# A change to a kernel

A Trainium2 kernel in raw Bass. Each change is traced through the code before it is run; then its result is given, and at the end why.

## The inputs

From the reference program:

~~~python
D_MODEL = 2048
BATCH = 1
SEQ = 256
DEPTH = 1
HEAD_DIM = 128
N_HEADS_DSA = 8
N_HEADS_MOBA = 8
KV_LATENT = 256
IDX_HEADS = 16
IDX_DIM = 64
DSA_TOPK_MAX = 256
MOBA_BLOCK = 256
MOBA_TOPK_MAX = 3
N_MEM = 256
N_HEADS_MEM = 4
D_FF = -(-8 * D_MODEL // (3 * 256)) * 256
ATTN_Q_BLOCK = 128
MOBA_Q_BLOCK = 64
DSA_WIDTH = N_HEADS_DSA * HEAD_DIM
MOBA_WIDTH = N_HEADS_MOBA * HEAD_DIM
MEM_WIDTH = N_HEADS_MEM * HEAD_DIM
SPLIT_SIZES = (DSA_WIDTH, KV_LATENT, IDX_HEADS * IDX_DIM, IDX_DIM, IDX_HEADS,
               MOBA_WIDTH, MOBA_WIDTH, MOBA_WIDTH, D_MODEL, D_MODEL)
IN_WIDTH = sum(SPLIT_SIZES)
ALPHA = (2.0 * DEPTH) ** 0.25
BETA = (8.0 * DEPTH) ** -0.25
LN_EPS = 1e-5
CHUNK = 64
Q_BLOCK = 128
N_HEADS = 4
BRANCH_W = N_HEADS * HEAD_DIM
N_BRANCH = 3
LEFT_CHUNKS = 8
BAND = (LEFT_CHUNKS + 1) * CHUNK
MAX_REL = 128
N_REL = 2 * MAX_REL + 1
QKVG_COLS = N_BRANCH * 4 * BRANCH_W
IN_COLS = QKVG_COLS + N_HEADS + N_BRANCH * D_MODEL
EPS = 1e-6
NEG = -1e30
def setup_inputs(seed=0):
    out = dict(first_inputs(seed))
    for name, value in second_inputs(seed + 1).items():
        if name != "x":
            out[name + "_2"] = value
    return out
def setup_inputs(seed=0):
    import zlib
    import numpy as np
    out = dict(_drawn_inputs(seed))
    spreads = {}
    factors = {'b_gate': 8.0,
     'kv_norm_g': 8.0,
     'idx_k_norm_g': 8.0,
     'idx_k_norm_b': 8.0,
     'norm_g_2': 7.067,
     'b_f_2': 64.0,
     'b_gate_2': 8.0,
     'qk_norm_g_2': 8.0}
    for name, (base, spread) in spreads.items():
        noise = np.random.default_rng([zlib.crc32(name.encode()), seed]).standard_normal(out[name].shape)
        drawn = base * np.exp(spread * noise) if base else spread * noise
        out[name] = __import__('jax').numpy.asarray(drawn.astype(out[name].dtype))
    for name, factor in factors.items():
        out[name] = (out[name] * factor).astype(out[name].dtype)
    return out
~~~

## The kernel

This version passes the check below. Parts that the changes do not touch are left out, as marked.

~~~python
from contextlib import ExitStack, contextmanager
import concourse.bass as bass
from concourse import mybir
F32 = mybir.dt.float32
F32R = mybir.dt.float32r
ACT = mybir.ActivationFunctionType
ALU = mybir.AluOpType
AX = mybir.AxisListType
ds = bass.ds
P = 128
S = 256
R = S // P
D = 2048
KT = D // P
HD = 128
NB = 512
GK = 2
SLOTS = 4
AHEAD = 2
H_DSA, H_MOBA, H_MEM, H_B2 = 8, 8, 4, 4
LAT, IDX_H, IDX_D = 256, 16, 64
# ... lines 22 to 34 left out
C_QDSA = 0
C_LAT = C_QDSA + H_DSA * HD
C_QIDX = C_LAT + LAT
C_KIDX = C_QIDX + IDX_H * IDX_D
# ... lines 39 to 44 left out
KIDX_W = IDX_D + IDX_H
FIRST_W = LAT + KIDX_W
LN_FILL = (19, 15)
FFN_PARTS = ((0, 4), (4, 4), (8, 3))
G_UV = (1 + 2 + 2 + 4 + 2) * KT // GK
# ... lines 50 to 61 left out
class Counts:
# ... lines 63 to 65 left out
    def value(self, name, back=0):
        fixed = self.base.get(name, 0) + self.local.get(name, 0) - back
        if self.loop_at is None:
            return fixed
        i, key = self.loop_at
        step = self.per.get((key, name), 0)
        assert fixed > 0 or step == 0 or self.per.get("counting"), (key, name, fixed)
        return fixed + i * step if step else fixed
    def next(self, name, n=1):
        self.local[name] = self.local.get(name, 0) + n
        return self.value(name)
    def mark(self, mark, name):
        self.per[("mark", mark)] = self.value(name)
    def at(self, mark):
# ... lines 80 to 98 left out
def two_blocks(nc, a, out, per):
    ctx = ExitStack()
    with ctx:
# ... lines 102 to 104 left out
        def sem(name):
            if name not in sems:
                sems[name] = ctx.enter_context(nc.semaphore("s_" + name))
            return sems[name]
        stage = sb("stage", [P, SLOTS, GK, NB])
        w_hi = sb("w_hi", [P, SLOTS, GK, NB], F32R)
        w_lo = sb("w_lo", [P, SLOTS, GK, NB], F32R)
        x_hi = sb("x_hi", [P, KT, S], F32R)
        x_lo = sb("x_lo", [P, KT, S], F32R)
# ... lines 114 to 126 left out
        v_st = sb("v_st", [P, R, HD])
# ... lines 128 to 150 left out
        (qi_st, relu_s, score, lat_nat, lat_t, kidx2, kidx_t, w_uk_st, bias_d, bias_m, w_idx, kv_g,
         ik_g, ik_b) = shared(
# ... lines 153 to 155 left out
            ("lat_nat", [P, R, LAT], F32),
# ... lines 157 to 159 left out
            ("w_uk_st", [P, LAT], F32),
# ... lines 161 to 163 left out
            ("kv_g", [P, LAT], F32),
# ... lines 165 to 170 left out
        wf = sb("wf", [P, KT, H_B2], F32)
        wf2 = sb("wf2", [P, KT, 2 * H_B2], F32R)
        f_t = sb("f_t", [2 * H_B2, S], F32)
        g_col = sb("g_col", [P, KT], F32)
        sb("pad_small", [P, 1024])
        (qkm_t, vm, qi_t, qd_t, oh, ol, gate_a) = shared(
            ("qkm_t", [P, 2 * H_MOBA, S], F32), ("vm", [P, R, H_MOBA * HD], F32),
            ("qi_t", [P, IDX_H // 2, S], F32), ("qd_t", [P, H_DSA, S], F32),
            ("oh", [P, H_DSA, S], F32R), ("ol", [P, H_DSA, S], F32R), ("gate_a", [P, R, D], F32))
        (_, _, v_dsa) = shared(
            ("pad1", [P, 2 * H_MOBA, S], F32), ("pad2", [P, R, H_MOBA * HD], F32),
            ("v_dsa", [P, R, H_DSA * HD], F32))
        (_, gate_b) = shared(("pad", [P, 3 * 8 * S], F32), ("gate_b", [P, R, D], F32))
        x_res = sb("x_res", [P, R, D])
        (mem_nat, mem_hi, mem_lo, kmem_t, vmem) = shared(
            ("mem_nat", [P, R, D], F32), ("mem_hi", [P, KT, S], F32R), ("mem_lo", [P, KT, S], F32R),
            ("kmem_t", [P, H_MEM, S], F32), ("vmem", [P, R, H_MEM * HD], F32))
# ... lines 188 to 195 left out
        x_in = gate_a
        ps = ctx.enter_context(nc.psum_tensor("b_ps", [P, 8, NB], F32))
        ACC, TP, SC, AUX, PT, OT = 0, 2, 4, 5, 6, 7
        MEM_SC, MEM_PT = (ACC, ACC + 1, SC, AUX), (PT, TP, TP + 1, PT)
        mem_exp = (logits[:, 0, :], logits[:, 1, :], nat[:, 0, :], nat[:, 1, :])
        mem_pt = (probs_t, aux_a, probs_t, aux_a)
        mem_out = [ps[:, bank, 0:S] for bank in (OT, ACC, OT, ACC)]
        ext = nc.dram_tensor("rel_ext", [H_B2, 2 * S - 1], F32).ap()
        block = ctx.enter_context(nc.Block())
# ... lines 205 to 211 stand in the diff
            def group(w, row, col, n=NB):
                slot = c.local.get("g", 0) + (c.base.get("g", 0))
                slot %= SLOTS
                back = c.value("g", SLOTS - 1)
                if some(back):
                    sp.wait_ge(sem("lo_done"), back)
                for at, width_, to in ((col, n, 0),) if n == NB else ((C_LAT, LAT, 0), (C_KIDX, KIDX_W, LAT)):
                    src = w[row:row + GK * P, ds(at, width_)].rearrange("(t p) n -> p t n", p=P)
                    sp.dma_start(stage[:, slot, :, to:to + width_], src).then_inc(sem(f"landed{slot}"), 16)
                c.next("g")
            def blockw(w, row, col, kts=KT, n=NB):
                for j in range(kts // GK):
                    group(w, row + j * GK * P, col, n)
            def blocks(name, w, row, col, count, kts=KT):
                with c.loop(sp, name, count) as i:
                    blockw(w, row, col + i * NB, kts)
            def x_chunk(n):
                cols = slice(n * NB, (n + 1) * NB)
                sp.dma_start(x_in[:, :, cols], a["x"][:, cols].rearrange("(r p) n -> p r n", p=P))\
# ... lines 231 to 245 stand in the diff
                blockw(a["w_in"], 0, C_VM + b * NB)
            for b in range(H_DSA * HD // NB):
                slot = c.value("g") % SLOTS
                sp.wait_ge(sem("lo_done"), c.value("g", SLOTS - 1))
                src = a["w_uv"][b * 4 * LAT:(b + 1) * 4 * LAT, :].rearrange("(h t p) d -> t p h d", p=P, t=GK)
                for t in range(GK):
                    sp.dma_start(stage[:, slot, t, :].rearrange("p (h d) -> p h d", h=4), src[t])\
                      .then_inc(sem(f"landed{slot}"), 16)
                c.next("g")
            for gcol, wo in ((C_GA, a["w_o_dsa"]), (C_GB, a["w_o_moba"])):
                blocks(f"gate{gcol}", a["w_in"], 0, gcol, 4)
                blocks(f"up{gcol}", wo, 0, 0, 4, 8)
            blocks("w_out", a["w_out"], 0, 0, 4)
            for b in range(2):
                blockw(a["w_kv_mem"], 0, b * NB)
            blockw(a["w_q_mem"], 0, 0)
            for b in range(4):
                blockw(a["w_o_mem"], 0, b * NB, 4)
            for f0, nf in FFN_PARTS:
                with c.loop(sp, f"ffn_in{f0}", nf) as i:
                    blockw(a["w_ffn_in"], 0, (i + f0) * NB)
                    blockw(a["w_ffn_in"], 0, (i + f0) * NB + D_FF)
                if nf == 4:
                    blocks(f"ffn_out{f0}", a["w_ffn_out"], f0 * NB, 0, 4, 4 * nf)
                else:
                    with c.loop(sp, f"ffn_out{f0}", 2) as i:
                        for b in range(2):
                            blockw(a["w_ffn_out"], f0 * NB, (i * 2 + b) * NB, 4 * nf)
            for n in range(3):
                for b in range(4):
                    blockw(a["w_in_2"], 0, (4 * n + (0, 1, 3, 2)[b]) * BR_W)
                blocks(f"gate2_{n}", a["w_in_2"], 0, C_G2 + n * D, 4)
                with c.loop(sp, f"up2_{n}", 2) as i:
                    for b in range(2):
                        blockw(a["w_up_2"], n * BR_W, (i * 2 + b) * NB, 4)
            for b in range(4):
                blockw(a["w_out_2"], 0, b * NB)
            assert c.value("g") == N_GROUPS, (c.value("g"), N_GROUPS)
            for b in range(4):
                sp.wait_ge(sem("tile_out1"), c.at(f"final{b}"))
# ... lines 286 to 289 left out
        def _(pool):
            c = Counts("pool", per)
            def load(dst, src, name, **how):
                pool.dma_start(dst, src, **how).then_inc(sem(name), 16)
# ... lines 294 to 316 left out
            for t, (lo, hi) in enumerate(TILE_COLS):
# ... lines 318 to 325 left out
            for t, (lo, hi) in enumerate(((0, S), (S, CW))):
# ... lines 327 to 337 left out
            pool.wait_ge(sem("ext"), 16)
            for edge, at in ((row[:, 0:side], side), (row[:, side + 2 * MAX_REL + 1:], side + 2 * MAX_REL)):
                pool.tensor_copy(edge, row[:, at:at + 1].to_broadcast([H_B2, side])).then_inc(sem("pool_step"), 1)
                pool.wait_ge(sem("pool_step"), c.next("pool_step"))
            load(ext, row, "ext")
            pool.wait_ge(sem("tp_free"), c.at("q_idx"))
            pool.tensor_copy(qi_st[:, :, :], qi_t[:, 0:2, :]).then_inc(sem("qi_staged"), 1)
# ... lines 345 to 347 left out
            with c.loop(pool, "qk_m", 3) as i:
                pool.wait_ge(sem("idx_done"), c.next("idx_done", 4))
                pool.tensor_copy(qi_st[:, :, :], qi_t[:, ds(i * 2 + 2, 2), :]).then_inc(sem("qi_staged"), 1)
            def stage_values(h):
                pool.wait_ge(sem("o_done"), h + 1)
                pool.tensor_copy(v_st[:, :, :], v_dsa[:, :, ds(h * HD, HD)]).then_inc(sem("v_staged"), 1)
            pool.wait_ge(sem("tile_out0"), c.at("v_dsa"))
            pool.wait_ge(sem("tile_out1"), c.at("v_dsa"))
            with c.loop(pool, "dsa", H_DSA - 1) as i:
                stage_values(i)
                pool.wait_ge(sem("x_done"), i + 2)
                load(w_uk_st[:, :], a["w_uk"][ds((i + 1) * HD, HD), :], "uk")
            stage_values(H_DSA - 1)
            def stage_heads(name, n, q_src, v_src):
                with c.loop(pool, name, n) as i:
                    pool.wait_ge(sem("s_done"), i + c.at(name + "s"))
                    pool.tensor_copy(q_st[:, :], flat(q_src[:, ds(i, 1), :])).then_inc(sem("q_staged"), 1)
                    pool.wait_ge(sem("o_done"), i + c.at(name + "o"))
                    pool.tensor_copy(v_st[:, :, :], v_src[:, :, ds(i * HD, HD)]).then_inc(sem("v_staged"), 1)
            def merge(name, merged, gate, tiles):
                with c.loop(pool, name, D // NB) as i:
                    cols = ds(i * NB, NB)
# ... lines 370 to 374 left out
            stage_heads("moba", H_MOBA, qkm_t[:, 0:H_MOBA, :], vm)
            pool.wait_ge(sem("s_done"), H_MOBA + c.at("mobas"))
            load(x_res[:, :, :], a["x"].rearrange("(r p) n -> p r n", p=P), "x_res")
            merge("merge_b", gate_a, gate_b, c.at("ups_b"))
            c.mark("summed1", "summed")
            pool.wait_ge(sem("tile_out1"), c.at("merged"))
            load(vec_a[:, :], rows(a["ln_g"][0, :]), "vec")
            load(vec_b[:, :], rows(a["ln_b"][0, :]), "vec")
            pool.wait_ge(sem("tp_free"), c.at("fed"))
# ... lines 384 to 421 left out
            pool.wait_ge(sem("ext"), 32)
            for n in range(3):
                pool.wait_ge(sem("tp_free"), c.at(f"q2_{n}"))
                pool.wait_ge(sem("tile_out1"), c.at(f"v2_{n}"))
                stage_heads(f"branch{n}", H_B2, q2_t if n < 2 else k2_t, v2)
                if n < 2:
                    pool.wait_ge(sem("tile_out1"), c.at(f"gates2_{n}"))
                    load(vec_a[:, :], rows(a["b_gate_2"][0, (n + 1) * D:(n + 2) * D]), "vec")
                if n == 0:
                    pool.wait_ge(sem("s_read"), c.at("forget"))
                    pool.wait_ge(sem("tile_out1"), c.at("ups0") + 4)
                    for h in range(H_B2):
                        for lo, hi in TILE_COLS:
                            src = bass.AP(tensor=ext.tensor, offset=ext.offset + h * (2 * S - 1) + P,
                                          ap=[[1, P], [1, hi - lo]])
                            load(bias4[:, h, lo:hi], src, "rel")
                            pool.wait_ge(sem("rel"), c.next("rel", 16))
                else:
                    merge(f"merge{n}", merged2, gate2, c.at(f"ups{n}"))
                    c.mark(f"summed_b{n}", "summed")
        @block.tensor
        def _(pe):
            c = Counts("pe", per)
            mm, T = nc.tensor.matmul, nc.tensor.transpose
            def group(kt, first, last, hi, lo, n=NB):
                slot = (c.base.get("g", 0) + c.local.get("g", 0)) % SLOTS
                pe.wait_ge(sem("lo_done"), c.next("lo_done"))
                for r in range(R):
                    if first and some(c.value(f"tile_out{r}")):
                        pe.wait_ge(sem(f"tile_out{r}"), c.value(f"tile_out{r}"))
                    for t in range(GK):
                        rows = slice(r * P, (r + 1) * P)
                        for k, (x, w) in enumerate(((hi, w_hi), (hi, w_lo), (lo, w_hi))):
                            ins = mm(ps[:, ACC + r, 0:n], x[:, kt + t, rows], w[:, slot, t, 0:n],
                                     start=first and t == 0 and k == 0, stop=last and t == GK - 1 and k == 2)
                    if r == 1:
                        ins.then_inc(sem("w_used"), 1)
                    elif last:
                        ins.then_inc(sem("tile0_done"), 1)
                c.next("g")
            def weights(kts=KT, hi=x_hi, lo=x_lo, n=NB, hook=None, before=None):
                groups = kts // GK
                for j in range(groups):
                    if before:
                        before(j)
                    group(j * GK, j == 0, j == groups - 1, hi, lo, n)
                    if hook:
                        hook(j)
                for r in range(R):
                    c.next(f"tile_out{r}")
            def turn(ready):
                pe.wait_ge(sem("tp_free"), c.value("tp_free"))
                for r in range(R):
                    ready(r)
                    for j in range(4):
                        ins = T(ps[:, TP + j // 2, (j % 2) * S + r * P:(j % 2) * S + (r + 1) * P],
                                nat[:, r, j * P:(j + 1) * P], ident[:, :])
                        if r == 1 and j % 2:
                            ins.then_inc(sem("tp_done"), 1)
# ... lines 481 to 486 left out
            def feed_batch(src, t):
                for kk in range(2):
                    for r in range(R):
                        ins = T(ps[:, TP + t % 2, kk * S + r * P:kk * S + (r + 1) * P],
                                src[:, r, (2 * t + kk) * P:(2 * t + kk + 1) * P], ident[:, :])
                ins.then_inc(sem("tp_done"), 1)
                c.next("tp_free")
            def keep_warm(n):
                for _ in range(n):
                    T(ps[:, OT, 0:P], ident[:, :], ident[:, :])
            def feed_weights(src, ready, **how):
                pe.wait_ge(sem("tp_free"), c.value("tp_free"))
                fill = how.pop("fill", (0, 0))
                keep_warm(fill[0])
                for t in range(2):
                    ready(t)
                    feed_batch(src, t)
                last = how.pop("hook", None)
                warm = how.pop("warm", None)
                if warm:
                    warm()
                def before(j):
                    issued = min(j + 2, KT // 2)
                    pe.wait_ge(sem("tp_free"), c.value("tp_free", issued - j - 1))
                def after(j):
                    if j + 2 < KT // 2:
                        if j == 0:
                            keep_warm(fill[1])
                        ready(j + 2)
                        feed_batch(src, j + 2)
                    if last:
                        last(j)
                weights(before=before, hook=after, **how)
# ... lines 520 to 526 left out
            def scores(pairs):
                pe.wait_ge(sem("s_read"), c.value("s_read"))
                for t, (lo, hi) in enumerate(TILE_COLS):
                    for k, (q, keys) in enumerate(pairs):
                        ins = mm(ps[:, SC, lo:hi], q[:, t * P:(t + 1) * P], keys(hi - lo),
# ... lines 532 to 541 left out
            def weigh(bank, col, v0, v1):
                mm(ps[:, bank, col:col + S], v0, probs_t[:, 0:S], start=True, stop=False)
                return mm(ps[:, bank, col + P:col + S], v1, probs_t[:, S:CW], start=False, stop=True)
# ... lines 545 to 549 left out
                c.next("o_free")
            for name in TOKENS["pe"]:
                pe.nop().then_inc(sem(name), 1)
            pe.wait_ge(sem("ident"), 1)
            def x_landed(t):
# ... lines 555 to 561 stand in the diff
                        turn(left)
                    if then:
                        then(j)
                return hook
            def keys_and_latent(j):
# ... lines 567 to 572 left out
                T(ps[:, TP, S:S + P], kidx2[:, 0, :], ident[:, :]).then_inc(sem("tp_done"), 1)
# ... lines 574 to 577 left out
                ins.then_inc(sem("tp_done"), 1)
                c.next("tp_free", 2)
            def index_head(j):
# ... lines 581 to 584 left out
                if n == 0:
                    pe.wait_ge(sem("qi_staged"), c.next("qi_staged"))
                pe.wait_ge(sem("idx_read"), c.value("idx_read"))
                for t, (lo, hi) in enumerate(TILE_COLS):
                    ins = mm(ps[:, AUX, lo:hi], qi_st[half, n // 2, t * P:(t + 1) * P],
# ... lines 590 to 597 stand in the diff
                weights(hook=turn_first(index_head))
            weights(hook=turn_first())
            weights()
            pe.wait_ge(sem("idx_read"), c.value("idx_read"))
            pe.wait_ge(sem("lat_lo"), 1)
            for b in range(H_DSA * HD // NB):
                weights(kts=GK, hi=lat_hi, lo=lat_lo)
            with c.loop(pe, "dsa", 4) as i:
                def query_latent(h):
                    pe.wait_ge(sem("uk"), c.next("uk", 16))
                    pe.wait_ge(sem("x_ready"), c.value("x_ready"))
                    for ct in range(2):
                        ins = mm(ps[:, AUX, ct * S:(ct + 1) * S], w_uk_st[:, ct * P:(ct + 1) * P],
                                 qd_t[:, ds(h, 1), :], start=True, stop=True)
# ... lines 612 to 641 left out
            km_t = qkm_t[:, H_MOBA:, :]
            with c.loop(pe, "moba", 4) as i:
                def head_scores(h, keys):
                    pe.wait_ge(sem("q_staged"), c.next("q_staged"))
                    scores([(q_st, lambda n: keys[:, ds(h, 1), 0:n])])
# ... lines 647 to 660 left out
            def feed_one(src, t):
                pe.wait_ge(sem("tp_free"), c.value("tp_free", 0 if t == 0 else 1))
                feed_batch(src, t)
            def merged_by(mark, n):
                pe.wait_ge(sem("summed"), max(1, c.at(mark) - D // NB + n + 1))
            def feed_when(src, mark, batches):
                def hook(j):
                    if j in batches:
                        t = batches[j]
                        merged_by(mark, t // 2)
                        feed_one(src, t)
                return hook
            def fed_by(batches):
                def before(j):
                    issued = KT // 2 - len([q for q in batches if q >= j])
# ... lines 676 to 742 left out
            def forget_logits(j):
# ... lines 744 to 746 left out
                for kt in range(KT):
                    for x in (x_hi, x_lo):
                        ins = mm(ps[0:2 * H_B2, AUX, 0:S], wf2[:, kt, :], x[:, kt, :],
                                 start=kt == 0 and x is x_hi, stop=kt == KT - 1 and x is x_lo)
                ins.then_inc(sem("f_done"), 1)
            for n in range(3):
# ... lines 753 to 764 left out
                def forget_at(j):
                    if n == 0 and j == 0:
                        pe.wait_ge(sem("logf_ready"), 1)
                        mm(ps[:, AUX, 0:4], upto[:, 0, 0:P], logf[:, 0, :], start=True, stop=True)
                        mm(ps[:, AUX, 4:8], upto[:, 0, P:S], logf[:, 0, :], start=True, stop=False)
                        mm(ps[:, AUX, 4:8], upto[:, 1, P:S], logf[:, 1, :], start=False, stop=True)\
                            .then_inc(sem("f_done"), 1)
                    if n == 0 and j % 2 == 1:
                        pe.wait_ge(sem("ck_in"), c.next("ck_in"))
                        for t in range(R):
                            ins = mm(ps[:, AUX, 0:S], ones[:, :], aux_a[:, t * S:(t + 1) * S],
# ... lines 776 to 782 left out
                if n == 0:
                    feed_weights(x_res, normed(2), hook=forget_logits, fill=LN_FILL)
# ... lines 785 to 790 left out
                with c.loop(pe, f"branch{n}", 4) as i:
                    def soft(j):
                        if j == 0:
                            pe.wait_ge(sem("q_staged"), c.next("q_staged"))
                            scores([(q_st, lambda m: k2_t[:, ds(i, 1), 0:m])])
# ... lines 796 to 799 left out
                    def stick(j):
                        if j == 0:
                            pe.wait_ge(sem("q_staged"), c.next("q_staged"))
                            pe.wait_ge(sem("s_read"), c.value("s_read"))
                            for t, (lo, hi) in enumerate(((0, S), (S, CW))):
                                ins = mm(ps[:, SC, lo:hi], q_st[:, t * P:(t + 1) * P],
                                         q2_t[:, ds(i, 1), t * P:S], start=True, stop=True)
                            ins.then_inc(sem("s_done"), 1)
                            c.next("s_read")
                        if j == 3:
                            pe.wait_ge(sem("p_ready"), c.next("p_ready"))
                            mm(ps[:, PT, 0:S], lower[:, :], aux_b[:, 0:S], start=True, stop=False)
                            mm(ps[:, PT, P:S], ones[:, :], aux_b[:, S:CW], start=False, stop=True)
                            mm(ps[:, PT, S:CW], lower[:, :], aux_b[:, S:CW], start=True, stop=True)\
# ... lines 814 to 829 left out
        @block.scalar
        def _(act):
            c = Counts("act", per)
            def split():
                g = c.value("hi")
# ... lines 835 to 841 stand in the diff
                    act.wait_ge(sem("w_used"), used)
                n = width(g)
                act.activation(w_hi[:, slot, :, 0:n], stage[:, slot, :, 0:n], ACT.Copy)\
                   .then_inc(sem("hi"), 1)
                c.next("hi")
            def weights(kts=KT, hook=None):
                groups = kts // GK
                for j in range(groups):
                    for _ in range(1 if groups == 1 else 2 if j == 0 else 0 if j == groups - 1 else 1):
                        split()
                    c.next("w_used")
                    if hook:
                        hook(j)
            def tile_done(r):
                if r == 0:
                    act.wait_ge(sem("tile0_done"), c.next("tile0_done"))
                else:
                    act.wait_ge(sem("w_used"), c.value("w_used"))
            def evac(dst, func=ACT.Copy, nat_free=True, scale=None):
                for r in range(R):
                    tile_done(r)
                    if r == 0 and nat_free:
                        act.wait_ge(sem("tp_done"), c.value("tp_done"))
                    by = 1.0 if scale is None else scale[:, r:r + 1]
                    act.activation(dst(r), ps[:, ACC + r, :], func, scale=by).then_inc(sem(f"tile_out{r}"), 1)
                    c.next(f"tile_out{r}")
            def to_nat(func=ACT.Copy, scale=None):
                evac(lambda r: nat[:, r, :], func, scale=scale)
            def skip_block():
                c.next("tile0_done")
                for r in range(R):
                    c.next(f"tile_out{r}")
            def hi_batch(dst, t, scale=None):
                act.wait_ge(sem("tp_done"), c.next("tp_done"))
                if scale is None:
                    ins = act.activation(dst, ps[:, TP + t % 2, :].rearrange("p (k s) -> p k s", k=2), ACT.Copy)
                else:
                    for k in range(2):
                        ins = act.activation(dst[:, k, :], ps[:, TP + t % 2, k * S:(k + 1) * S], ACT.Identity,
                                             scale=scale[:, 2 * t + k:2 * t + k + 1])
                ins.then_inc(sem("hi_t"), 1)
            def hi_part(dst, n):
                for t in range(n):
                    hi_batch(dst(t), t)
            def feed_weights(dst, scale=None, hook=None):
                for t in range(2):
                    hi_batch(dst[:, 2 * t:2 * t + 2, :], t, scale)
                def after(j):
                    if j + 2 < KT // 2:
                        hi_batch(dst[:, 2 * j + 4:2 * j + 6, :], j + 2, scale)
                    if hook:
                        hook(j)
                weights(hook=after)
# ... lines 895 to 897 left out
            def exps():
                act.wait_ge(sem("nmax"), c.next("nmax"))
                c.next("s_read")
                for t, (lo, hi) in enumerate(TILE_COLS):
# ... lines 902 to 904 left out
            def probs_out(used):
                act.wait_ge(sem("t_done"), c.next("t_done"))
                act.wait_ge(sem(used), c.value(used))
                act.activation(probs_t[:, 0:CW], ps[:, PT, 0:CW], ACT.Copy).then_inc(sem("pt_ready"), 1)
# ... lines 909 to 936 stand in the diff
                c.next("tp_done", 2)
            with c.loop(act, "qk_m", 4):
                def index_head(j):
                    if j % 2 == 0:
# ... lines 941 to 945 left out
                to_nat()
                c.next("tp_done", 2)
# ... lines 948 to 953 left out
            for b in range(H_DSA * HD // NB):
                weights(kts=GK)
# ... lines 956 to 958 left out
            with c.loop(act, "dsa", 4) as i:
                def aux_out(dst, used):
                    act.wait_ge(sem("x_done"), c.next("x_done"))
                    act.wait_ge(sem(used), c.value(used))
                    act.activation(dst[:, :], ps[:, AUX, :], ACT.Copy).then_inc(sem("x_ready"), 1)
                def dsa(j):
                    if j in (0, 2):
                        aux_out(aux_a, "s_done")
                    elif j in (1, 4):
                        if j == 4:
                            out_hi(flat(oh[:, ds(i * 2, 1), :]))
# ... lines 970 to 973 left out
                    elif j == 7:
                        out_hi(flat(oh[:, ds(i * 2 + 1, 1), :]))
                weights(hook=dsa)
                skip_block()
            def up(name, gate, tiles):
                with c.loop(act, name, 4) as i:
                    g = gate[:, :, ds(i * NB, NB)]
# ... lines 981 to 984 left out
                    skip_block()
            up("up_a", gate_a, tiles_a)
            tiles_b = c.value("tile_out1")
            with c.loop(act, "moba", 4) as i:
                def moba(j):
                    if j in (0, 3):
                        if j == 3:
                            out_hi(flat(oh[:, ds(i * 2, 1), :]))
# ... lines 993 to 995 left out
                    if j == 6:
                        out_hi(flat(oh[:, ds(i * 2 + 1, 1), :]))
                weights(hook=moba)
                skip_block()
            def feed_when(batches):
                def hook(j):
                    if j in batches:
                        t = batches[j]
                        hi_batch(x_hi[:, 2 * t:2 * t + 2, :], t)
                return hook
            for b in range(4):
# ... lines 1007 to 1011 left out
                skip_block()
            weights(hook=feed_when(FED_UP_B[4]))
            skip_block()
            with c.loop(act, "w_out", 3):
                weights()
                skip_block()
            feed_weights(mem_hi)
            to_nat()
            c.next("tp_done", 2)
# ... lines 1021 to 1093 left out
            def log1p_exp(x, src, count):
                act.wait_ge(sem(count), c.next(count))
                act.activation(x, src, ACT.Abs).then_inc(sem("act_step"), 1)
# ... lines 1097 to 1171 left out
        def _(dve):
            c = Counts("dve", per)
            def split():
                g = c.value("lo_done")
                if isinstance(g, int) and g >= N_GROUPS:
                    return
                slot = (c.base.get("lo_done", 0) + c.local.get("lo_done", 0)) % SLOTS
                dve.wait_ge(sem("hi"), c.next("hi"))
                n = width(g)
                dve.tensor_tensor(w_lo[:, slot, :, 0:n], stage[:, slot, :, 0:n],
                                  w_hi[:, slot, :, 0:n].bitcast(F32), ALU.subtract).then_inc(sem("lo_done"), 1)
                c.next("lo_done")
            def weights(kts=KT, hook=None):
                groups = kts // GK
                for j in range(groups):
                    for _ in range(1 if groups == 1 else 2 if j == 0 else 0 if j == groups - 1 else 1):
                        split()
                    c.next("w_used")
                    if hook:
                        hook(j)
            def tile_done(r):
                if r == 0:
                    dve.wait_ge(sem("tile0_done"), c.next("tile0_done"))
                else:
                    dve.wait_ge(sem("w_used"), c.value("w_used"))
            def skip_block():
                c.next("tile0_done")
                for r in range(R):
                    c.next(f"tile_out{r}")
            def heads_in(dst, scale=None):
                for t in range(2):
                    dve.wait_ge(sem("tp_done"), c.next("tp_done"))
                    src = ps[:, TP + t, :].rearrange("p (k s) -> p k s", k=2)
                    if scale is None:
                        ins = dve.tensor_copy(dst(t), src)
                    else:
                        ins = dve.tensor_scalar(dst(t), src, scale, None, ALU.mult)
                    ins.then_inc(sem("tp_free"), 1)
                    c.next("tp_free")
# ... lines 1211 to 1227 left out
            def feed_weights(hi, lo, scale=None, norm=None):
                def batch(t):
                    lo_batch(hi[:, 2 * t:2 * t + 2, :], lo[:, 2 * t:2 * t + 2, :], t, scale)
                if norm:
                    norm(0)
                for t in range(2):
                    batch(t)
                if norm:
                    norm(1)
                weights(hook=lambda j: batch(j + 2) if j + 2 < KT // 2 else None)
# ... lines 1238 to 1242 left out
            def logits_in(bias, op=ALU.add):
# ... lines 1244 to 1248 left out
                for t, (lo, hi) in enumerate(TILE_COLS):
# ... lines 1250 to 1253 left out
            def normalise(tiles, x, ready=("exp_done",)):
# ... lines 1255 to 1257 left out
                for t, (lo, hi) in enumerate(tiles):
# ... lines 1259 to 1267 left out
            def gates_in(gate, vec, i, by=None):
                for r in range(R):
                    tile_done(r)
                    out_, bias = gate[:, r, ds(i * NB, NB)], vec[:, ds(i * NB, NB)]
                    if by is None:
                        ins = dve.tensor_tensor(out_, ps[:, ACC + r, :], bias, ALU.add)
                    else:
                        ins = dve.scalar_tensor_tensor(out=out_, in0=ps[:, ACC + r, :], scalar=by[:, r:r + 1],
# ... lines 1276 to 1278 left out
            def gated(gate, merged, i, add):
                gated_at(gate, merged, ds(i * NB, NB), add)
            def gated_at(gate, merged, cols, add):
                dve.wait_ge(sem("gate_ready"), c.next("gate_ready"))
                for r in range(R):
                    tile_done(r)
                    dst = gate if add else merged
                    dve.tensor_tensor(dst[:, r, cols], ps[:, ACC + r, :], gate[:, r, cols], ALU.mult)\
                       .then_inc(sem(f"tile_out{r}"), 1)
                    c.next(f"tile_out{r}")
            def residual(i, alpha, stat):
                cols = ds(i * NB, NB)
                for r in range(R):
                    tile_done(r)
                    x = x_res[:, r, cols]
                    dve.scalar_tensor_tensor(out=x, in0=x, scalar=alpha, in1=ps[:, ACC + r, :],
                                             op0=ALU.mult, op1=ALU.add).then_inc(sem(f"tile_out{r}"), 1)
                    c.next(f"tile_out{r}")
                    if stat:
                        dve.wait_ge(sem(f"tile_out{r}"), c.value(f"tile_out{r}"))
                        dve.bn_stats(flat(stats[:, r, ds(i, 1), :]), x_res[:, r, cols]).then_inc(sem("dve_step"), 1)
# ... lines 1300 to 1323 left out
                dve.wait_ge(sem("norm_ready"), c.next("norm_ready"))
                rescale(slice(0, NB // 2))
            def norm_chunk(n):
                cols = slice(NB // 2, NB) if n == 0 else slice(NB, 2 * NB)
                centre(cols)
# ... lines 1329 to 1341 stand in the diff
                dve.tensor_copy(kidx2[:, r, 0:IDX_D], ps[:, ACC + r, LAT:LAT + IDX_D])
                dve.tensor_scalar(w_idx[:, r, :], ps[:, ACC + r, LAT + IDX_D:FIRST_W],
# ... lines 1344 to 1350 stand in the diff
                dve.wait_ge(sem("root"), c.next("root"))
                dve.reciprocal(rstd[:, 0:n], sd[:, 0:n]).then_inc(sem("dve_step"), 1)
                dve.wait_ge(sem("dve_step"), c.next("dve_step"))
            def key_moments():
                for r in range(R):
# ... lines 1356 to 1361 left out
            def latent_squares():
                for r in range(R):
                    dve.tensor_tensor(aux_a[:, 0:LAT], lat_nat[:, r, :], lat_nat[:, r, :], ALU.mult)\
                        .then_inc(sem("dve_step"), 1)
                    dve.wait_ge(sem("dve_step"), c.next("dve_step"))
                    dve.tensor_reduce(ssq[:, r:r + 1], aux_a[:, 0:LAT], AX.X, ALU.add).then_inc(sem("dve_step"), 1)
                    dve.wait_ge(sem("dve_step"), c.next("dve_step"))
            def keys_normed():
                inverse_of_root(R)
                var_of(ssq[:, 0:R], R, 1.0 / LAT, LN_EPS)
# ... lines 1372 to 1389 left out
            def small_norms(j):
                if j == 1:
                    key_moments()
                elif j == 2:
                    latent_squares()
                elif j == 4:
                    keys_normed()
                elif j == 6:
                    latent_normed()
            dve.wait_ge(sem("ext"), 32)
            def index_head(b, j):
                if j % 2:
                    return
                dve.wait_ge(sem("idx_read"), c.next("idx_read"))
                for t, (lo, hi) in enumerate(TILE_COLS):
                    ins = dve.scalar_tensor_tensor(
                        out=score[:, lo:hi], in0=relu_s[:, lo:hi],
# ... lines 1407 to 1410 left out
            def keys_and_latent():
                dve.wait_ge(sem("tp_done"), c.next("tp_done"))
                dve.tensor_copy(kidx_t[:, :], ps[:, TP, 0:S]).then_inc(sem("tp_free"), 1)
                dve.wait_ge(sem("tp_done"), c.next("tp_done"))
# ... lines 1415 to 1430 stand in the diff
                    if b >= 4:
                        if j == 0 and b == 4:
                            dve.wait_ge(sem("const"), 1)
                        index_head(b - 4, j)
                weights(hook=q_hook)
                skip_block()
            def take8(t, rounds):
                lo, hi = TILE_COLS[t]
                for _ in range(rounds):
# ... lines 1440 to 1446 left out
            for b in range(2):
                def hook(j):
                    if b == 0 and j == 0:
                        heads_of(7)
# ... lines 1451 to 1456 left out
                skip_block()
            for b in range(H_DSA * HD // NB):
                weights(kts=GK)
                skip_block()
# ... lines 1461 to 1466 left out
            with c.loop(dve, "dsa", 4) as i:
                def dsa(j):
# ... lines 1469 to 1471 left out
                    if j == 4:
                        out_lo(flat(oh[:, ds(i * 2, 1), :]), flat(ol[:, ds(i * 2, 1), :]))
# ... lines 1474 to 1480 left out
                    if j == 7:
                        gates_in(gate_a, vec_a, i)
                        out_lo(flat(oh[:, ds(i * 2 + 1, 1), :]), flat(ol[:, ds(i * 2 + 1, 1), :]))
# ... lines 1484 to 1488 left out
            c.per[("mark", "mobao")] = 1 + H_DSA
            with c.loop(dve, "moba", 4) as i:
                def moba(j):
                    if j in (0, 3):
                        if j == 3:
                            out_lo(flat(oh[:, ds(i * 2, 1), :]), flat(ol[:, ds(i * 2, 1), :]))
# ... lines 1495 to 1499 left out
                    if j == 6:
                        out_lo(flat(oh[:, ds(i * 2 + 1, 1), :]), flat(ol[:, ds(i * 2 + 1, 1), :]))
# ... lines 1502 to 1505 left out
            def feed_when(batches):
                def hook(j):
                    if j in batches:
                        t = batches[j]
                        lo_batch(x_hi[:, 2 * t:2 * t + 2, :], x_lo[:, 2 * t:2 * t + 2, :], t)
# ... lines 1511 to 1535 left out
            def mem_maxima(h):
                dve.wait_ge(sem("s_done"), c.next("s_done"))
                src = ps[:, MEM_SC[h], :].rearrange("p (r k) -> p r k", r=R)
                dve.tensor_reduce(mem_max[:, h, :], src, AX.X, ALU.max).then_inc(sem("dve_step"), 1)
# ... lines 1540 to 1564 left out
            def hidden(feeding=False, hook=None):
# ... lines 1566 to 1571 left out
                for r in range(R):
                    tile_done(r)
                    dve.wait_ge(sem(f"tile_out{r}"), c.value(f"tile_out{r}"))
                    if r == 0:
                        dve.wait_ge(sem("tp_done"), c.value("tp_done"))
# ... lines 1577 to 1620 left out
            for n in range(3):
# ... lines 1622 to 1710 left out
                if n == 2:
                    dve.wait_ge(sem("summed"), c.at("summed_b1"))
# ... lines 1713 to 1808 left out
~~~

## The check

Each version is built for the chip and then run in the instruction-level simulator with its race detector on. The run must end, and the outputs must be finite and agree with the reference within bounds. A version can fail by a data race, a semaphore race, a deadlock, NaN or inf, wrong values, a read of memory that it has not written, or a refusal by the build. The simulator fills memory that was never written with NaN and refuses most reads of bytes that still belong to an earlier tile.

## Change 1, to the kernel above

~~~diff
--- before.py
+++ after.py
@@ -205,7 +205,7 @@
         def flat(x):
             return x.rearrange("p a n -> p (a n)")
         def width(g):
-            return NB if not isinstance(g, int) or g >= KT // GK else FIRST_W
+            return FIRST_W if isinstance(g, int) and 1 <= g // (KT // GK) < 2 else NB
         @block.sync
         def _(sp):
             c = Counts("sp", per)
@@ -231,15 +231,16 @@
                   .then_inc(sem(f"x_in{n}"), 16)
             x_chunk(0)
             c.next("g")
-            group(a["w_in"], GK * P, C_LAT, FIRST_W)
+            group(a["w_in"], GK * P, C_QIDX)
             x_chunk(1)
-            group(a["w_in"], 2 * GK * P, C_LAT, FIRST_W)
-            group(a["w_in"], 3 * GK * P, C_LAT, FIRST_W)
+            group(a["w_in"], 2 * GK * P, C_QIDX)
+            group(a["w_in"], 3 * GK * P, C_QIDX)
             x_chunk(2)
             x_chunk(3)
             for j in range(4, KT // GK):
-                group(a["w_in"], j * GK * P, C_LAT, FIRST_W)
-            blocks("q_idx", a["w_in"], 0, C_QIDX, 2)
+                group(a["w_in"], j * GK * P, C_QIDX)
+            blockw(a["w_in"], 0, C_LAT, n=FIRST_W)
+            blockw(a["w_in"], 0, C_QIDX + NB)
             blocks("q_dsa", a["w_in"], 0, C_QDSA, 2)
             blocks("qk_m", a["w_in"], 0, C_QM, 4)
             for b in range(2):
@@ -555,7 +556,7 @@
                 if t % 2 == 0:
                     pe.wait_ge(sem(f"x_in{t // 2}"), 16)
             keep_warm(15)
-            feed_weights(x_in, x_landed, n=FIRST_W, warm=lambda: keep_warm(3))
+            feed_weights(x_in, x_landed, warm=lambda: keep_warm(3))
             def turn_first(then=None):
                 def hook(j):
                     if j == 0:
@@ -590,8 +591,8 @@
                              kidx_t[half, 0:hi - lo], start=True, stop=True)
                 ins.then_inc(sem("idx_done"), 1)
                 c.next("idx_read")
+            weights(n=FIRST_W, hook=turn_first())
             weights()
-            weights(hook=turn_first())
             weights(hook=turn_first(keys_and_latent))
             weights(hook=turn_first())
             for b in range(4):
@@ -835,7 +836,7 @@
                 if isinstance(g, int) and g >= N_GROUPS:
                     return
                 slot = (c.base.get("hi", 0) + c.local.get("hi", 0)) % SLOTS
-                parts = 2 if isinstance(g, int) and (g < KT // GK or G_UV <= g < G_UV + H_DSA * HD // NB) else 1
+                parts = 2 if isinstance(g, int) and (width(g) == FIRST_W or G_UV <= g < G_UV + H_DSA * HD // NB) else 1
                 act.wait_ge(sem(f"landed{slot}"), c.next(f"landed{slot}", 16 * parts))
                 used = c.value("hi", SLOTS - 1)
                 if some(used):
@@ -909,28 +910,28 @@
             def out_hi(dst):
                 act.wait_ge(sem("o_done"), c.next("o_done"))
                 act.activation(dst, ps[:, OT, 0:S], ACT.Copy).then_inc(sem("oh_done"), 1)
-            for at, width_, to in ((C_LAT, LAT, 0), (C_KIDX, KIDX_W, LAT)):
-                src = a["w_in"][0:GK * P, ds(at, width_)].rearrange("(t p) n -> p t n", p=P)
-                act.dma_start(stage[:, 0, :, to:to + width_], src).then_inc(sem("landed0"), 16)
+            src = a["w_in"][0:GK * P, C_QIDX:C_QIDX + NB].rearrange("(t p) n -> p t n", p=P)
+            act.dma_start(stage[:, 0, :, :], src).then_inc(sem("landed0"), 16)
             for name in TOKENS["act"]:
                 act.nop().then_inc(sem(name), 1)
-            split()
             for t in range(KT // 2):
                 hi_batch(x_hi[:, 2 * t:2 * t + 2, :], t)
                 if t > 0:
                     split()
-                c.next("w_used")
+                    c.next("w_used")
+            c.next("w_used")
             for _ in range(AHEAD):
                 split()
+            to_nat()
+            weights()
             skip_block()
+            c.next("tp_done", 2)
             def small_roots(j):
                 if j in (3, 5):
                     root(sd[:, 0:R])
-            for b in range(2):
-                weights(hook=small_roots if b == 0 else None)
-                to_nat()
-                c.next("tp_done", 2)
-            c.next("tp_done", 2)
+            weights(hook=small_roots)
+            to_nat()
+            c.next("tp_done", 2 + 2)
             for b in range(2):
                 weights()
                 to_nat()
@@ -1329,13 +1330,19 @@
                 rescale(cols)
             for name in TOKENS["dve"]:
                 dve.nop().then_inc(sem(name), 1)
-            split()
             for t in range(KT // 2):
                 lo_batch(x_hi[:, 2 * t:2 * t + 2, :], x_lo[:, 2 * t:2 * t + 2, :], t)
                 if t > 0:
                     split()
-                c.next("w_used")
-            split()
+                    c.next("w_used")
+            c.next("w_used")
+            skip_block()
+            for _ in range(AHEAD):
+                split()
+            def heads_of(b):
+                dst, b = (qi_t, b) if b < 2 else (qd_t, b - 2) if b < 4 else (qkm_t, b - 4)
+                heads_in(lambda t: dst[:, b * 4 + 2 * t:b * 4 + 2 * t + 2, :])
+            weights(hook=lambda j: heads_of(0) if j == 0 else None)
             for r in range(R):
                 tile_done(r)
                 dve.tensor_copy(lat_nat[:, r, :], ps[:, ACC + r, 0:LAT])
@@ -1344,7 +1351,6 @@
                                   IDX_D ** -0.5 * IDX_H ** -0.5, None, ALU.mult)\
                    .then_inc(sem(f"tile_out{r}"), 1)
                 c.next(f"tile_out{r}")
-            split()
             def var_of(x, n, mean, eps):
                 dve.tensor_scalar(sd[:, 0:n], x, mean, eps, ALU.mult, ALU.add).then_inc(sem("var"), 1)
             def inverse_of_root(n):
@@ -1415,16 +1421,13 @@
                 dve.tensor_copy(lat_t[:, :, :], ps[:, TP + 1, :].rearrange("p (k s) -> p k s", k=2))\
                    .then_inc(sem("tp_free"), 1)
                 c.next("tp_free", 2)
-            def heads_of(b):
-                dst, b = (qi_t, b) if b < 2 else (qd_t, b - 2) if b < 4 else (qkm_t, b - 4)
-                heads_in(lambda t: dst[:, b * 4 + 2 * t:b * 4 + 2 * t + 2, :])
-            for b in range(8):
+            for b in range(1, 8):
                 def q_hook(j):
-                    if b > 0 and j == 0:
+                    if b > 1 and j == 0:
                         heads_of(b - 1)
                         if b == 2:
                             c.mark("q_idx", "tp_free")
-                    if b == 0:
+                    if b == 1:
                         small_norms(j)
                     if b == 2 and j == 2:
                         keys_and_latent()
~~~

### Trace

1. Hunks in order.
   - `width(g)`: the 336-column groups move from 0..7 to 8..15.
   - sp: block 0 streams `C_QIDX`, block 1 the latent pair, block 2 `C_QIDX + NB`; loop `q_idx` goes.
   - pe feed: `n` becomes 512.
   - pe: block 1 gains `n=FIRST_W` and `turn_first()`; block 2 loses its turn.
   - act split: `parts` follows `width(g)`.
   - act prologue: one DMA for group 0, one split fewer, `to_nat` after block 0, block 1 skipped, `small_roots` in block 2.
   - dve prologue: the first `split()` moves behind the loop, block 0 skipped, `heads_of(0)` in block 1, latent evacuation after it.
   - dve: the `split()` after that evacuation goes.
   - dve loop: `range(1, 8)`, `small_norms` at `b == 1`.

2. Sizes: KT // GK = 8, FIRST_W = 256 + 80 = 336. Groups 8..15 give g // 8 = 1, so 336; group 16 gives 512. A symbolic g gives 512. The splits of 8..15 fall in the prologue and in plain `weights()`, outside any `c.loop`, so g is an int there.

3. Landed counts. Group 0: act's single `act.dma_start(stage[:, 0, :, :], src)` adds 16, and act waits for landed0 >= 16. Group 4 waits for 32, group 8 for 64 (two DMAs), group 12 for 96. On sp, `blockw(a["w_in"], 0, C_LAT, n=FIRST_W)` takes the two-part branch in `group`, adding 32 per group. Reuse of slot 0 by group 4 waits for `lo_done` >= 1. G_UV = 88 is unmoved, since the block count is unmoved. The DMA shapes agree: [128, 2, 512] on both sides. The Trainium skill's DMA page wants the full increment before the data is used; every wait asks for exactly that.

4. Columns: 16 * 64 = 1024, so `C_QIDX` and `C_QIDX + NB` cover both halves. Latent groups fill 0:336 of a slot and pe reads `w[:, slot, t, 0:n]` with n = 336. Block 0 fills all 512 PSUM columns before `to_nat` reads them. No unwritten bytes here.

5. Do the split counts meet? Act: 7 in the loop (t = 1..7) plus AHEAD 2 gives 9; before, 1 + 7 + 2 = 10. Dve: 7 + 2 = 9, also one fewer than before. Each 8-group `weights` makes 2 + 6 = 8. So the lead falls from two groups to one on both engines. At the end the guard `g >= N_GROUPS` still returns, after one surplus call rather than two. `w_used` counts 7 + 1 = 8 on both, as before.

6. Does the smaller lead hang? Prologue: pe group 0 needs split 0, which follows batch 1, fed before the group. Group j needs split j after batch j + 1, fed in `after(j - 1)`. Group 7 needs split 7, the first of the two after the loop. Act's split 7 waits for `w_used` >= 4, split 8 for >= 5. In a later block, act at hook j has split up to 8b + j + 2, so a hook may wait for pe work up to hook j + 2. Printed hooks that wait, such as `small_roots` at 3 and 5 against dve at 1, 4 and 6, stay inside that. Hooks in left-out lines could need more; nothing printed shows one.

7. Block 0 evacuation. Act waits for tile0_done >= 1, tp_done >= 8, then w_used >= 8, and raises each tile_out to 1. Pe group 8 waits for tile_out0 >= 1 and tile_out1 >= 1 before overwriting banks 0 and 1. While act reads bank 0, pe writes bank 1: different banks, which the PSUM page of the Trainium skill allows.

8. Block 1. Pe after group 8 runs `turn`, which waits for tp_free >= 8. Dve splits 9 and 10, then `heads_of(0)` waits for the two `tp_done`. Act issues splits 9 and 10 after `to_nat`, so no cycle forms. Dve's evacuation follows `skip_block()`: tile0_done 2, w_used 16, tile_out 2. Act's `skip_block` agrees at 2, and pe waits for 2 at group 16.

9. `tp_done` on act: 8, +2 after block 1 = 10; block 2's `to_nat` waits for 10, so nat is free of block 0's transposes. Then +4 = 14 covers block 2's turn and the key pair in block 3. The old total was 14 at the same place. The `q_idx` mark stays 8 + 2 + 2 = 12 in `tp_free`, so pool's copy from `qi_t` still waits for both halves.

10. Norms: `small_norms` now runs in block 2, after the evacuation closing block 1; pe's `keys_and_latent` remains in block 3. Do the norms see the evacuated values? The waits of `key_moments` are in left-out lines; a wait on the running tile_out value would be 2 now, but a literal 1 would already be met by act. The printed pattern in `residual` uses `c.value`. The waits in pe's `keys_and_latent` are left out as well.

11. `dve.wait_ge(sem("ext"), 32)` stands before the q loop. `heads_of(0)` used to come after it and now comes before. The wait looks like protection of `row`, which pool's `load(ext, row, "ext")` reads. If `row` shared bytes with `qi_t`, dve's writes would be unordered against that DMA. The line that places `row` is left out. The norms, also after the wait before, still follow it and write scratch such as `aux_a`, an equally fitting reason for it. No printed line makes `row` part of `qi_t`.

12. Does `qi_t`, written a block earlier, overlay `x_in` (`gate_a`)? Both are named in one `shared` list; the layout function is left out. Even if they met, `turn` needs tp_free >= 8, so every transpose of `x_in` has ended before `heads_of(0)` writes.

13. Weighing: counts, slots, banks, widths and columns all close. The riskiest new access is act's read of bank 0 for block 0, closed by pe's `wait_ge(sem(f"tile_out{r}"), ...)` at group 8. What remains is the move of `heads_of(0)` ahead of the `ext` wait, and unseen waits in `key_moments`; either would appear as a data race. The forecast is a pass.

Verdict before the run: it passes the check (chance of passing: 73 in 100).

### Result

The version failed with a data race.

~~~text
RaceCondition: Single-core race (core 0)
WRITE(b_qi_t) without proper synchronization with prior op READ(b_gate_b) which is Pool instruction #26, but this WRITE is only synchronized with Pool instructions through #7.
Prior Instruction I-2022 :  PL TensorCopy wait:S[s_ext]>=16 out=[dt.float32@b_gate_b_set:[[4096, 4], [1, 127]]] in=[dt.float32@b_gate_b_set+127:[[4096, 4], [0, 127]]]  update:S[s_pool_step]++1
Current Instruction I-13200 : DVE TensorCopy wait:S[s_tp_done]>=9 out=[dt.float32@b_qi_t_set:[[2048, 128], [1, 512]]] in=[dt.float32@b_ps_set+1024:[[4096, 128], [1, 512]]]  update:S[s_tp_free]++1
~~~

## Trying a fix

Step 11 raised this hazard but did not settle it. DVE's write of `b_qi_t`, waiting `s_tp_done` >= 9, is the first copy of `heads_of(0)`. Pool instruction #26, an edge copy, reads `row` in `b_gate_b`. DVE is synchronized only through Pool #7, having passed no `ext` >= 32.

~~~diff
--- before.py
+++ after.py
@@ -1343,4 +1343,5 @@
                 dst, b = (qi_t, b) if b < 2 else (qd_t, b - 2) if b < 4 else (qkm_t, b - 4)
                 heads_in(lambda t: dst[:, b * 4 + 2 * t:b * 4 + 2 * t + 2, :])
+            dve.wait_ge(sem("ext"), 32)
             weights(hook=lambda j: heads_of(0) if j == 0 else None)
             for r in range(R):
@@ -1403,5 +1404,4 @@
                 elif j == 6:
                     latent_normed()
-            dve.wait_ge(sem("ext"), 32)
             def index_head(b, j):
                 if j % 2:
~~~

The count 32 follows both edge copies and the DMA that reads `row`, so every write of `qi_t`, and every later norm, is ordered behind them. The wait now precedes the splits of block 1, `heads_of(0)` and the evacuation of block 1, so a cycle would need Pool to depend on one of these, directly or through another engine, before its `ext` load, and no printed line does. The unseen waits of `key_moments` could still hide a second race. A pass is the likelier end. Chance of passing: 77 in 100.

The patched version passed the check.

The run confirms that the order supplied was the missing one and that nothing else stops this version in the check; it was not run on a chip. The patch cures the fault and keeps the new column order. It orders slightly more than the race needs: the first two DVE splits of block 1 also wait for `ext`. The same wait inside the hook, just before `heads_of(0)`, would leave them out; that form was not run.

## Why change 1 failed

The rule that decides is a plain one: a write on one engine needs synchronization with another engine's prior read of its bytes. Before the change `heads_of(0)` ran in `q_hook`, behind `dve.wait_ge(sem("ext"), 32)`, and that wait protected it.

The overlap fits the printed sizes. The pad before `gate_b` is 3 * 8 * S = 6144 floats, and `qkm_t` plus `vm` before `qi_t` are 4096 + 2048 = 6144. The waits of `heads_in` are on `tp_done`, which says nothing of Pool's copies.

A chip could be harmed: the Trainium skill's overview says engines run in parallel, ordered only by semaphores, and calls unsynced access to one memory a real hazard (not run).

The trace in hindsight. Step 11 went wrong. It named the true pair, `row` against `qi_t`, and the moved wait, then dropped it with "No printed line makes `row` part of `qi_t`" and with `aux_a` as "an equally fitting reason". That took no overlap for granted without testing it.

The printed code pointed the other way. `ext` reaches 32 only when `load(ext, row, "ext")` has finished reading `row`. No printed DVE line reads the tensor `ext`, so the wait fits a guard of `row`'s bytes against later DVE writes, and `heads_of(0)` had just become an earlier one. The equal 6144 floats put `gate_b` in `qi_t`'s place if the two `shared` lists start at one address, which the left-out layout function decides and the message bears out; that `row` lies in `gate_b` is shown by the message alone. Step 13 named the move as a remaining risk and still forecast a pass. Its other open risk, the unseen waits of `key_moments`, raised nothing in the run of the patched version.

Step 6 has a small slip: splits up to 8b + j + 2 holds only to j = 6. At j = 7 no split is made, so block 1 stops at 16, not 17. The 9 splits against 10 hold.

To carry over. When a change moves an access ahead of a semaphore wait on the same engine, list the accesses on other engines or DMA queues that the wait ordered before it, those earlier than the increment included. Where one of them shares bytes with the moved access and either of the two is a write, some other order must remain. For shared layouts, use the pad sizes to compare the places.
